# A change to a kernel

A Trainium2 kernel in raw Bass. Each change is traced through the code before it is run; then its result is given, and at the end why.

## The inputs

From the reference program:

~~~python
D_MODEL = 1024
BATCH = 1
SEQ = 1024
DEPTH = 4
DEC_BATCH = 8
DEC_SEQ = 1
PAST_LEN = 1024
PAGE_SIZE = 128
N_MIXERS = 3
N_RET = (DEPTH + 2) // 3
N_DIFF = (DEPTH + 1) // 3
N_LRU = DEPTH // 3
RET_HEADS = 4
RET_DK = 256
RET_DV = 512
RET_QK = RET_HEADS * RET_DK
RET_V = RET_HEADS * RET_DV
RET_CHUNK = 128
DIFF_HEADS = 8
DIFF_DK = 64
DIFF_DV = 2 * DIFF_DK
DIFF_QK = DIFF_HEADS * 2 * DIFF_DK
DIFF_V = DIFF_HEADS * DIFF_DV
Q_BLOCK = 128
LRU_WIDTH = 1536
LRU_BLOCKS = 12
LRU_BW = LRU_WIDTH // LRU_BLOCKS
CONV_W = 4
LRU_C = 8.0
NORM_EPS = 1e-6
kernel_name = 'hybrid_ret_diffattn_rglru_step'
~~~

The reference program's inputs, by name, type and shape:

~~~text
x_prompt: float32 [1, 1024, 1024]
x_sample: float32 [8, 1, 1024]
state_ret: float32 [2, 8, 4, 256, 512]
cache_k: float32 [1, 80, 128, 8, 128]
cache_v: float32 [1, 80, 128, 8, 128]
page_table: int32 [8, 8]
state_lru_h: float32 [1, 8, 1536]
state_lru_conv: float32 [1, 8, 3, 1536]
norm_g: float32 [4, 1024]
ret_w_in: float32 [2, 1024, 6144]
ret_w_out: float32 [2, 2048, 1024]
diff_w_in: float32 [1, 1024, 4096]
diff_q_gain: float32 [1, 64]
diff_k_gain: float32 [1, 64]
diff_lam_q1: float32 [1, 64]
diff_lam_k1: float32 [1, 64]
diff_lam_q2: float32 [1, 64]
diff_lam_k2: float32 [1, 64]
diff_sub_gain: float32 [1, 128]
diff_w_out: float32 [1, 1024, 1024]
lru_w_in: float32 [1, 1024, 3072]
lru_conv_w: float32 [1, 4, 1536]
lru_conv_b: float32 [1, 1536]
lru_wa: float32 [1, 12, 128, 128]
lru_ba: float32 [1, 1536]
lru_wx: float32 [1, 12, 128, 128]
lru_bx: float32 [1, 1536]
lru_lambda: float32 [1, 1536]
lru_w_out: float32 [1, 1536, 1024]
~~~

## The kernel

This version passes the check below. Parts that the changes do not touch are left out, as marked.

~~~python
from contextlib import ExitStack
import math
import numpy as np
import concourse.bass as bass
from concourse import mybir
P = 128
D_MODEL = 1024
SEQ = 1024
NS = 8
T = SEQ + NS
KT = D_MODEL // P
CHUNKS = [(0, 384), (384, 384), (768, 264)]
NC_ = len(CHUNKS)
WMAX = 384
NBLK = SEQ // P
# ... lines 16 to 22 left out
DH, DV = 8, 128
# ... lines 24 to 38 left out
def constants():
    ident = np.eye(P, dtype=np.float32)
# ... lines 41 to 53 left out
    return {"c_ident": ident, "c_ret": ret, "c_dist": dist, "c_sdist": sdist}
class Chain:
    def __init__(self, eng, sem):
        self.eng, self.sem, self.n, self.off = eng, sem, 0, 0
    def link(self, ins):
        self.n += 1
        ins.then_inc(self.sem, 1)
        self.eng.wait_ge(self.sem, self.n + self.off)
    def loop(self, i, start, per):
        self.at, self.per = self.n, per
        self.off = (i - start) * per
    def done(self, rounds):
        assert self.n - self.at == self.per, (self.n - self.at, self.per)
        self.n = self.at + self.per * rounds
        self.off = 0
class Pos:
    def __init__(self, base, i=0, per=0):
        self.base, self.i, self.per = base, i, per
    def at(self, k):
        return self.base + k if self.per == 0 else self.i * self.per + (self.base + k)
    def half(self, k):
# ... lines 75 to 77 left out
        self.ap, self.size, self.at = ap, size, 0
    def take(self, *shape):
        n = int(np.prod(shape))
        assert self.at + n <= self.size, f"arena: {self.at + n} of {self.size}"
        v = self.ap[:, self.at:self.at + n]
        self.at += n
        names = "abcd"[:len(shape)]
        if len(shape) > 1:
            kw = {names[i]: shape[i] for i in range(1, len(shape))}
            v = v.rearrange(f"p ({' '.join(names)}) -> p {' '.join(names)}", **kw)
        return v
# ... lines 89 to 94 left out
def trunk(nc, A, LAYERS=4):
    ctx = ExitStack()
    with ctx:
        def sb(name, shape, dt=F32):
            return ctx.enter_context(nc.sbuf_tensor(name, shape, dt))
        def sem(name):
            return ctx.enter_context(nc.semaphore(name))
# ... lines 102 to 107 left out
        ident, ones = sb("ident", [P, P]), sb("ones", [P, P])
        ss = sb("ss", [P, T])
        rst = sb("rst", [P, WMAX])
# ... lines 111 to 117 stand in the diff
        on_d = nc.dram_tensor("scratch_on", (2 * KT, P, T), F32, kind="Internal").ap()
        g_d = nc.dram_tensor("scratch_g", (2 * KT, P, T), F32, kind="Internal").ap()
        def arena():
            return Arena(arena_t[:, :], ASZ)
# ... lines 122 to 138 left out
        held = {x: sem(f"held_{x}") for x in ("sp", "pe", "dve")}
        def hold(eng, x):
            eng.sem_inc(held[x], 1)
        def w_block(w, row0, kt, col0):
            return w[row0:row0 + kt * P, :].rearrange("(k p) n -> p k n", p=P)[:, :, bass.ds(col0, P)]
        def load_w(sp, raw, j, src, kt=KT):
# ... lines 145 to 147 left out
        def split_hi(act, unit, raw, j, kt=KT):
            act.wait_ge(w_loaded[j % 2], raw.half(j) * 16 + 16)
            act.wait_ge(unit_ps, ps_val(unit.at(j), 2) - 2 * NC_)
            act.activation(Wh[:, j % 2, 0:kt * P], wraw[:, j % 2, 0:kt * P], ACT.Copy).then_inc(w_hi, 1)
# ... lines 152 to 183 left out
        def fill_parts(act, dve, pool, f, c):
            c0, w = CHUNKS[c]
            for k in range(FILL_K[f]):
                n = fill_tiles(f, c) + k
                if act is not None:
# ... lines 189 to 191 left out
                    act.activation(Hh[:, k, c0:c0 + w], hraw[:, n % 2, 0:w], ACT.Copy).then_inc(h_hi, 1)
# ... lines 193 to 269 left out
        def square_act(act, unit, j, m, c, sqb, sqn):
# ... lines 271 to 274 left out
            act.activation(sqb[:, (j + c) % 2, 0:w], x, ACT.Square).then_inc(sq_done, 1)
        al = arena()
# ... lines 277 to 283 left out
        def input_sp(sp):
            sp.sem_inc(raw_free, CR)
            sp.dma_start(ident[:, :], A["c_ident"]).then_inc(const_ld, 16)
# ... lines 287 to 296 left out
        def input_pe(pe):
            pe.wait_ge(const_ld, 32)
            nc.tensor.transpose(bank[6][:, 0:32], ngr[0:32, :], ident[0:32, 0:32]).then_inc(const_tr, 1)
# ... lines 300 to 318 left out
        def input_act(act):
            for c in range(NC_):
                c0, w = CHUNKS[c]
                for b in input_blocks(c):
                    act.wait_ge(xin_ps, 2 * b + 1)
                    act.activation(*input_evac(b, 0), ACT.Copy).then_inc(xin_a, 1)
                act.wait_ge(xin_a, input_blocks(c)[-1] + 1)
                act.wait_ge(xin_d, input_blocks(c)[-1] + 1)
                for k in range(KT):
# ... lines 328 to 330 left out
                    act.activation(sqb0[:, n % 2, 0:w], xT[:, k, c0:c0 + w], ACT.Square).then_inc(sq_done, 1)
# ... lines 332 to 357 left out
        def output_parts(layers):
# ... lines 359 to 378 left out
            def act_(act):
                for b in range(NBLK + 1):
# ... lines 381 to 383 left out
                    act.activation(*evac(b, 0), ACT.Copy).then_inc(y_a, 1)
# ... lines 385 to 399 left out
        al = arena()
# ... lines 401 to 428 left out
        def rsqrt(dve, ch, x, scale, y, t, last_sem=None):
            a = t[:, 0:1] if len(t.shape) == 2 else t[:, 0, :]
            b = t[:, 1:2] if len(t.shape) == 2 else t[:, 1, :]
            ch.link(nc.vector.tensor_scalar(a, x, scale, EPS, ALU.mult, ALU.add))
            ch.link(nc.vector.tensor_scalar(b.bitcast(I32), a.bitcast(I32), 1, None, ALU.logical_shift_right))
            ch.link(nc.vector.tensor_scalar(y.bitcast(I32), b.bitcast(I32), -1.0, float(0x5F3759DF),
                                            ALU.mult, ALU.add))
            for n in range(3):
                ch.link(nc.vector.tensor_tensor(b, y, y, ALU.mult))
                ch.link(nc.vector.scalar_tensor_tensor(b, b, -0.5, a, ALU.mult, ALU.mult))
                step = nc.vector.scalar_tensor_tensor(y, b, 1.5, y, ALU.add, ALU.mult)
                if n < 2 or last_sem is None:
                    ch.link(step)
                else:
                    step.then_inc(last_sem, 1)
# ... lines 444 to 448 left out
        def prior(n):
            return n + 1
        def done(n):
            return n + 2
        def ret_sp(sp, lay):
# ... lines 454 to 460 left out
            def head(h):
                sp.wait_ge(r_fo, h + (RH * j_ + 1))
                sp.dma_start(hc, A["c_ret"][bass.ds(h, 1), :, :].rearrange("a p n -> (a p) n")).then_inc(r_hc, 16)
# ... lines 464 to 494 left out
        def out_sp(sp, lay, wout, U, R, fills, stage_wait, loaded=0, after=None, late_wait=None):
# ... lines 496 to 611 left out
        def ret_pe(pe, lay):
            f = FILL_AT[lay]
            with pe.Fori(0, RH) as h:
                unit, raw, n1, n8, ntr = ret_places(lay, h)
                for s in range(36):
                    j, c = divmod(s, NC_)
                    unit_chunk(pe, unit, j, c, f)
                    if 1 <= s <= 18:
# ... lines 620 to 622 left out
                        pe.wait_ge(r_te, prior(ntr.at(s - 1)))
# ... lines 624 to 630 left out
                    if 0 <= t - 2 < NBLK:
                        r = t - 2
                        pe.wait_ge(r_on, done(n8.at(r)))
                        pe.wait_ge(r_te, prior(ntr.at(18 + r)))
# ... lines 635 to 637 left out
                    if 0 <= t - 1 < NBLK:
# ... lines 639 to 642 left out
                        pe.wait_ge(r_on, prior(n8.at(r)))
                        pe.wait_ge(r_su, prior(n8.at(r)))
# ... lines 645 to 655 left out
                    if 0 <= t - 2 < NS:
                        b = t - 2
                        pe.wait_ge(r_sd, prior(n8.at(min(t, NBLK))))
# ... lines 659 to 665 left out
                    if 0 <= t < NBLK:
                        if t == 0:
                            pe.wait_ge(unit_ev, ev_val(unit.at(7), 2))
                        pe.wait_ge(r_sd, prior(n8.at(t)))
# ... lines 670 to 673 left out
                    if 0 <= t - 1 < NS:
                        b = t - 1
                        pe.wait_ge(r_sn, prior(n8.at(b)))
# ... lines 677 to 684 left out
        def ret_act(act, lay):
            j_ = lay // 3
            with act.Fori(0, RH) as h:
                unit, raw, n1, n8, ntr = ret_places(lay, h)
                n2, n4, n6 = (Pos(x * RH * j_, h, x) for x in (2, 4, 6))
                for s in range(36):
# ... lines 691 to 696 left out
                    if j < 2:
                        if s == 0:
                            act.wait_ge(r_fo, prior(n1.at(0)))
                        act.activation(kT[:, j, c0:c0 + w], src, ACT.Copy, scale=RDK ** -0.5).then_inc(unit_ev, 1)
                    elif j < 6:
                        act.wait_ge(r_tr, done(ntr.at(s - 2)))
                        act.activation(kvc[:, s % 2, 0:w], src, ACT.Copy).then_inc(unit_ev, 1)
                    elif j < 8:
                        act.activation(qT[:, j - 6, c0:c0 + w], src, ACT.Copy).then_inc(unit_ev, 1)
# ... lines 706 to 713 left out
                    for b in (range(4) if s == 12 else [t] if 4 <= t < NS else []):
                        act.wait_ge(r_sst[b % 4], n2.at(b // 4) * 16 + 16)
                        act.wait_ge(r_so, prior(n8.at(0)) if b < 4 else done(n8.at(b - 4)))
# ... lines 717 to 728 left out
                    if 0 <= t - 1 < NBLK:
                        r = t - 1
                        act.wait_ge(r_o, done(n8.at(r)))
                        act.wait_ge(r_rs, prior(n8.at(r)))
                        act.activation(sqj[:, :], OB[:, :], ACT.Square, accum_out=osq[:, 0:1]).then_inc(r_sq, 1)
                    if 0 <= t - 1 < NS:
# ... lines 735 to 738 left out
                        act.activation(sx, sx, ACT.Copy, scale=gam).then_inc(r_sg, 1)
                    if 0 <= t - 1 < NBLK:
# ... lines 741 to 743 left out
                        act.activation(onb[:, :], OB[:, :], ACT.Copy, scale=o_r[:, 0:1]).then_inc(r_on, 1)
                    if 0 <= t - 2 < NS:
                        b = t - 2
                        act.wait_ge(r_sn, done(n8.at(b)))
                        act.dma_start(A["ret_state_sample"][j_, b, bass.ds(h, 1), :, :]
                                      .rearrange("a (x p) v -> p (a x) v", p=P), sring[:, b % 4, :, :])\
                           .then_inc(r_sst[b % 4], 16)
                    if t == 9:
                        act.wait_ge(r_su, done(n8.at(7)))
                        act.dma_start(A["ret_state_prompt"][j_, 0, bass.ds(h, 1), :, :]
                                      .rearrange("a (x p) v -> p (a x) v", p=P), St[:, :, :]).then_inc(r_S_st, 16)
                act.wait_ge(r_fo, done(n1.at(0)))
                act.dma_start(on_d[bass.ds(h * 4, 4), :, SEQ:T].rearrange("d p t -> p d t"), so[:, :, :])\
                   .then_inc(r_os_st, 16)
        def ret_dve(dve, ch, lay):
            with dve.Fori(0, RH) as h:
                unit, raw, n1, n8, ntr = ret_places(lay, h)
                ch.loop(h, 0, RCH)
                for s in range(36):
# ... lines 763 to 779 left out
                    if 0 <= t - 1 < NBLK:
# ... lines 781 to 786 left out
                        else:
                            dve.wait_ge(r_su, prior(n8.at(r)))
# ... lines 789 to 792 left out
                        dve.wait_ge(r_on, prior(n8.at(r)))
                        rsqrt(dve, ch, osq[:, 0:1], 1.0 / RDV, o_r[:, 0:1], nt1, r_rs)
                    if 0 <= t < NBLK:
# ... lines 796 to 799 left out
                        nc.vector.tensor_tensor(qdT[:, t % 2, :, :], qT[:, :, t * P:(t + 1) * P],
                                                qdec.rearrange("p (x n) -> p x n", x=1).to_broadcast([P, 2, P]),
# ... lines 802 to 816 left out
                    if t == 11:
                        dve.wait_ge(r_fin, done(n1.at(0)))
                        rsqrt(dve, ch, SC[:, 160:160 + NS], 1.0 / RDV, rs_s[:, :], nt)
                        nc.vector.tensor_tensor(so[:, :, :], so[:, :, :],
                                                rs_s[:, :].rearrange("p (x n) -> p x n", x=1).to_broadcast([P, 4, NS]),
# ... lines 822 to 830 left out
        al = arena()
        qf, kf = al.take(SEQ), al.take(SEQ)
        qtk, ktk = al.take(TX), al.take(TX)
        vf = al.take(NBLK, DV)
        strip = al.take(SEQ)
        sc2 = al.take(2, 2, SEQ)
        pT = al.take(2, NBLK, P)
# ... lines 838 to 845 stand in the diff
        lamv = sc2[:, 0, 0, 0:256].rearrange("p (a d) -> p a d", a=4)
        lam2, negl = al.take(2), al.take(1)
        ptab = al.take(NS * PAGES)
# ... lines 849 to 851 left out
        stok, sbt = al.take(2, PAGES, NS), al.take(PAGES)
        pTs = al.take(9 * NS)
        sself, smx, snm, sl, sef = (al.take(2) for _ in range(5))
# ... lines 855 to 862 stand in the diff
        SCB = psum[:, 2:4, :].rearrange("p a n -> p (a n)")
        QB = psum[:, 6:8, :].rearrange("p a n -> p (a n)")
        SSC = [SCB, QB]
        d_ld, d_tab, d_pk, d_set = sem("d_ld"), sem("d_tab"), sem("d_pk"), sem("d_set")
        d_tr, d_te = sem("d_tr"), sem("d_te")
# ... lines 868 to 870 left out
        d_qb = sem("d_qb")
        d_kld, d_vld = sems("d_kld", 2), sems("d_vld", 2)
        d_ku, d_vu = sem("d_ku"), sem("d_vu")
# ... lines 874 to 885 stand in the diff
        COLS = (0, 1, 3, 2)
        SLABS = {5: [0], 6: [1, 2], 7: [3, 4], 8: [5], 9: [6, 7]}
        T1_AT = {1: [0], 2: [1], 3: [2], 4: [3], 5: [4], 6: [5], 10: [9], 11: [10, 11]}
        EARLY = 5
# ... lines 890 to 895 stand in the diff
                if attn:
                    out += [("V", x) for x in V_AT.get(s, [])]
                if attn and 1 <= s <= 8:
                    out += [("B", s - 1, x) for x in range((s - 1) // 4 + 1)]
# ... lines 900 to 907 stand in the diff
        DN0, DN = len(diff_uses(True, False)), len(diff_uses(True, True))
        class Round:
            def __init__(self, i, proj, attn, dyn):
                uses = diff_uses(proj, attn)
                self.i, self.proj, self.attn = i, proj, attn
# ... lines 913 to 916 left out
                self.p1, self.p4, self.p8, self.p16 = (pos(-x, x) for x in (1, 4, 8, 16))
                self.base = Pos(DN0 - DN, i, DN) if dyn else Pos(0 if i == 0 else DN0 + (i - 1) * DN)
                self.tr = lambda *use: self.base.at(uses.index(use))
        def diff_rounds(eng, body, ch=None):
            body(Round(0, True, False, False))
            with eng.Fori(1, DH) as i:
                if ch is not None:
                    ch.loop(i, 1, DCH_PER)
                body(Round(i, True, True, True))
            if ch is not None:
                ch.done(DH - 1)
            body(Round(DH, False, True, False))
        def diff_sp(sp):
# ... lines 930 to 932 left out
            def slab(cache, ring, ld, used, n8, h, b):
                sp.wait_ge(used, n8.at(b) + 1)
                hold(sp, "sp")
                for p in range(PAGES):
# ... lines 937 to 940 left out
                    sp.dma_start(ring[:, b % 2, p * P:(p + 1) * P],
                                 cache[0, bass.ds(reg, 1), :, bass.ds(h, 1), :].rearrange("a t c d -> (a t) (c d)"))\
                      .then_inc(ld[b % 2], 16)
            def body(r, last_proj=False):
                i = r.i
                for what, x in (("V", 0), ("V", 1), ("K", 0), ("K", 1), ("W", 2), ("V", 2), ("W", 3), ("V", 3), ("V", 4), ("V", 5), ("V", 6), ("N", 0), ("V", 7), ("K", 2), ("K", 3), ("K", 4), ("K", 5), ("K", 6), ("N", 1), ("K", 7)):
                    if what == "V" and r.attn:
                        slab(A["cache_v"], vring, d_vld, d_vu, r.p8, i - 1, x)
# ... lines 949 to 962 left out
            with nc.allow_non_contiguous_dma(reason="a gain by partition"):
                sp.dma_start(sgf, A["diff_sub_gain"].rearrange("a d -> d a")).then_inc(d_ld, 16)
            sp.dma_start(gqb, A["diff_q_gain"].to_broadcast([P, 64])).then_inc(d_ld, 16)
            sp.dma_start(gkb, A["diff_k_gain"].to_broadcast([P, 64])).then_inc(d_ld, 16)
            for x, name in enumerate(("diff_lam_q1", "diff_lam_k1", "diff_lam_q2", "diff_lam_k2")):
                sp.dma_start(lamv[:, x, :], A[name].to_broadcast([P, 64])).then_inc(d_ld, 16)
# ... lines 969 to 972 left out
            with sp.Fori(1, DH - 1) as i:
                body(Round(i, True, True, True))
            body(Round(DH - 1, True, True, False), True)
            body(Round(DH, False, True, False))
            out_sp(sp, 1, wout, UNIT_AT[1] + 32, RAW_AT[1] + 32, [(4, 0)], diff_stage_wait, loaded=2,
                   after=lru_setup_sp if LAYERS > 2 else None)
# ... lines 979 to 985 stand in the diff
            sp.wait_ge(d_sfo, done(DH - 1))
            sp.wait_ge(d_te, done(DN0 + (DH - 1) * DN + len(diff_uses(False, True)) - 1))
        def diff_pe(pe):
            def body(r):
                def bank_free(*use):
                    pe.wait_ge(d_te, prior(r.tr(*use)))
                def scores(t, m):
                    pe.wait_ge(d_mx, prior(r.p16.at(2 * t + m)))
# ... lines 994 to 998 left out
                    last.then_inc(d_sc, 1)
                def probs(tb, half):
                    bank_free("B", tb, half)
                    for y in range(min(4, tb + 1 - 4 * half)):
                        b = 4 * half + y
                        last = nc.tensor.transpose(DTR[:, y * P:(y + 1) * P], sc2[:, tb % 2, 0, b * P:(b + 1) * P],
                                                   ident[:, :])
                    last.then_inc(d_tr, 1)
                for s in range(12):
                    if r.attn and s < NBLK:
                        if s == 0:
                            pe.wait_ge(d_te, r.base.at(0) + 1)
                        scores(s, 0)
                    for x in V_AT.get(s, []) if r.attn else []:
                        pe.wait_ge(d_vld[x % 2], (r.p4.at(x // 2) * PAGES) * 16 + 16 * PAGES)
                        bank_free("V", x)
                        for p in range(PAGES):
                            last = nc.tensor.matmul(DTR[:, 0:1], vring[:, x % 2, p * P:(p + 1) * P],
                                                    pTs[:, p * NS + x:p * NS + x + 1], start=(p == 0),
                                                    stop=(p == PAGES - 1))
                        last.then_inc(d_tr, 1)
                    if r.proj:
                        unit_chunk(pe, r.unit, s // NC_, s % NC_, FILL_AT[1], ks=range(0, KT // 2))
                    if r.attn and 1 <= s <= NBLK:
                        pe.wait_ge(d_pc, done(r.p8.at(s - 1)))
                        probs(s - 1, 0)
                    if r.attn and s < NBLK:
                        scores(s, 1)
                    if r.attn and NBLK // 2 < s <= NBLK:
                        probs(s - 1, 1)
                    if r.proj:
                        unit_chunk(pe, r.unit, s // NC_, s % NC_, FILL_AT[1], ks=range(KT // 2, KT))
                        for x in T1_AT.get(s, []):
# ... lines 1032 to 1034 left out
                            bank_free("T1", x)
                            for b, w in blocks_of(cs):
                                o = b * P - c0
                                last = nc.tensor.transpose(DTR[0:w, o:o + P], hraw[:, x % 2, o:o + w], ident[:, :])
                            last.then_inc(d_tr, 1)
                        if s == QB_AT:
                            pe.wait_ge(d_qs, done(r.n2.at(0)))
                            for b in range(NS):
                                last = nc.tensor.matmul(QB[:, b * P:(b + 1) * P],
                                                        ident[0:NS, b:b + 1].to_broadcast([NS, P]),
                                                        qtk[0:NS, SEQ:TX], start=True, stop=True)
                            last.then_inc(d_qb, 1)
                        if s in T2_AT:
                            x = (8, 9).index(s)
                            pe.wait_ge(d_kn, done(r.n2.at(x)))
                            for half in range(2):
                                bank_free(T2_AT[s], half)
                                for y in range(4):
                                    b = 4 * half + y
                                    last = nc.tensor.transpose(DTR[:, y * P:(y + 1) * P],
                                                               (qtk, ktk)[x][:, b * P:(b + 1) * P], ident[:, :])
                                last.then_inc(d_tr, 1)
                    if r.attn and 1 <= s <= NBLK:
                        tb = s - 1
                        pe.wait_ge(d_te, done(r.tr("B", tb, tb // 4)))
                        pe.wait_ge(d_on, prior(r.p8.at(tb)))
                        for b in range(tb + 1):
# ... lines 1062 to 1071 stand in the diff
                        nc.tensor.matmul(DTR[:, 0:NS], ones[:, :], osq2, start=True, stop=True).then_inc(d_tr, 1)
                    if r.proj and s == 9:
                        if r.attn:
                            pe.wait_ge(d_mx, done(r.p16.at(15)))
                        pe.wait_ge(d_sb, done(r.n1.at(0)))
                        hold(pe, "pe")
                        for m in range(2):
                            for p in range(PAGES):
                                last = nc.tensor.transpose(SSC[m][0:NS, p * P:(p + 1) * P], stok[:, m, p, :],
                                                           ident[:, :])
                        last.then_inc(d_st, 1)
                if r.proj:
                    pe.wait_ge(d_spc, done(r.n1.at(0)))
                    bank_free("P")
                    hold(pe, "pe")
                    for p in range(PAGES):
                        nc.tensor.transpose(DTR[:, p * NS:(p + 1) * NS], es[0:NS, 0, p * P:(p + 1) * P],
                                            ident[0:NS, 0:NS])
                    nc.tensor.matmul(DTR[:, 64:72], ones[0:NS, :], diagw[0:NS, :], start=True, stop=True)\
                      .then_inc(d_tr, 1)
            diff_rounds(pe, body)
            out_pe(pe, 1, UNIT_AT[1] + 32, [(4, 0)], LAST == 1)
        def diff_act(act):
# ... lines 1095 to 1098 left out
            def t1_copy(r, x):
# ... lines 1100 to 1103 left out
                act.wait_ge(d_tr, done(r.tr("T1", x)))
# ... lines 1105 to 1109 left out
                if cs == 2:
                    rows = {0: qtk[0:NS, SEQ:TX], 1: ktk[0:NS, SEQ:TX], 3: vs8[0:NS, :]}[js]
                    act.activation(rows, DTR[0:NS, 256:384], ACT.Copy)
                if x == 11:
                    act.activation(vsf, hraw[:, 1, 256:264], ACT.Copy)
                act.activation(dst[:, c0:c0 + nb * P], DTR[:, 0:nb * P], ACT.Copy).then_inc(d_te, 1)
                if x in (2, 5):
                    act.wait_ge(d_te, done(r.tr("T1", x)))
                    act.sem_inc(d_t3, 1)
            def body(r):
                i = r.i
                def g_store(c):
                    c0, w = CHUNKS[c]
                    act.wait_ge(unit_ev, ev_val(r.unit.at(2), c))
                    act.dma_start(g_d[bass.ds(i, 1), :, c0:c0 + w].rearrange("a p t -> (a p) t"),
                                  dgst[:, c % 2, 0:w]).then_inc(d_gst[c % 2], 16)
                for s in range(12):
                    j, c = divmod(s, NC_)
                    c0, w = CHUNKS[c]
                    for x in V_AT.get(s, []) if r.attn else []:
                        act.wait_ge(d_tr, done(r.tr("V", x)))
                        if x == 0:
                            act.wait_ge(d_sst, r.p1.at(0) * 16 + 16)
                        act.activation(osm[:, x:x + 1], DTR[:, 0:1], ACT.Copy).then_inc(d_te, 1)
                        act.sem_inc(d_vu, 1)
                    if r.attn and 1 <= s <= NBLK:
                        tb = s - 1
                        for half in range(tb // 4 + 1):
                            act.wait_ge(d_tr, done(r.tr("B", tb, half)))
# ... lines 1139 to 1149 stand in the diff
                        for m in range(2):
                            act.activation(sc2[:, s % 2, m, 0:W], sc2[:, s % 2, m, 0:W], ACT.Exp,
                                           bias=nm2[:, s % 2, m:m + 1], accum_out=l2[:, s % 2, m:m + 1]).then_inc(d_ex, 1)
                    if r.proj:
# ... lines 1154 to 1157 left out
                        if j != 2:
                            if s == 9:
                                act.wait_ge(unit_ev, ev_val(r.unit.at(2), 2))
                            if s < 2:
                                act.wait_ge(d_tr, r.base.at(0) + 1)
                            else:
                                act.wait_ge(d_tr, done(r.tr("T1", {9: 5, 10: 5}.get(s, s - 2))))
                            act.activation(hraw[:, s % 2, 0:w], src, ACT.Copy).then_inc(unit_ev, 1)
                        else:
                            act.wait_ge(d_gst[c % 2], (r.n1.at(0) if c == 1 else r.n2.at(c // 2)) * 16 + 16)
                            act.activation(dgst[:, c % 2, 0:w], src, ACT.Tanh, scale=0.5).then_inc(d_th, 1)
# ... lines 1169 to 1173 left out
                        if s in T2_AT:
                            dst = (qf, kf)[(8, 9).index(s)]
                            for half in range(2):
                                act.wait_ge(d_tr, done(r.tr(T2_AT[s], half)))
                                act.activation(dst[:, half * 512:(half + 1) * 512], DTR[:, :], ACT.Copy)\
                                   .then_inc(d_te, 1)
                        if s == 9:
                            act.wait_ge(d_kn, done(r.n2.at(1)))
                            act.dma_start(A["k_rows_prompt"][0, 0, :, bass.ds(i, 1), :]
                                          .rearrange("(b p) a d -> p b (a d)", p=P),
                                          ktk[:, 0:SEQ].rearrange("p (b d) -> p b d", b=NBLK)).then_inc(d_kst, 16)
                            act.dma_start(A["k_rows_sample"][0, :, 0, bass.ds(i, 1), :].rearrange("b a d -> b (a d)"),
# ... lines 1186 to 1200 stand in the diff
                            act.activation(es[0:NS, m, :], SSC[m][0:NS, :], ACT.Exp, bias=snm[0:NS, m:m + 1],
                                           accum_out=sl[0:NS, m:m + 1])
                        for m in range(2):
# ... lines 1204 to 1206 left out
                    if r.attn and s == 10:
                        act.wait_ge(d_sfo, done(r.p1.at(0)))
                        act.dma_start(on_d[bass.ds(i - 1, 1), :, SEQ:T].rearrange("a p t -> (a p) t"), osm)\
                           .then_inc(d_sst, 16)
                if r.proj:
                    t1_copy(r, 11)
                    act.wait_ge(d_te, done(r.tr("T1", 11)))
                    act.dma_start(A["v_rows_prompt"][0, 0, :, bass.ds(i, 1), :]
                                  .rearrange("(b p) a d -> p b (a d)", p=P), vf).then_inc(d_vst, 16)
                    act.dma_start(A["v_rows_sample"][0, :, 0, bass.ds(i, 1), :].rearrange("b a d -> b (a d)"),
# ... lines 1217 to 1223 stand in the diff
            pk = ppk[0:1, :].bitcast(I32).rearrange("o (b x) -> o b x", b=NS)
            ch.link(nc.vector.tensor_copy(pk, ids[:, :, 0:PAGES:3]))
            for y in (1, 2):
# ... lines 1227 to 1238 left out
            nc.vector.tensor_scalar(sgf, sgf, 1.0 - LAM_INIT, None, ALU.mult)
# ... lines 1240 to 1244 left out
            def max_scores(r, t, m):
                W = (t + 1) * P
                dve.wait_ge(d_sc, done(r.p16.at(2 * t + m)))
                if m == 0 and t >= 2:
                    dve.wait_ge(d_tr, done(r.tr("B", t - 2, (t - 2) // 4)))
                hold(dve, "dve")
                nc.vector.tensor_tensor_reduce(
                    out=sc2[:, t % 2, m, 0:W], in0=SCB[:, 0:W], in1=strip[:, SEQ - W:SEQ], scale=1.0,
                    scalar=-1e30, op0=ALU.add, op1=ALU.max, accum_out=mx2[:, t % 2, m:m + 1]).then_inc(d_mx, 1)
            def combine(r, tb):
# ... lines 1255 to 1261 stand in the diff
                                               sc2[:, tb % 2, 0, 0:W], ALU.mult, ALU.add).then_inc(d_pc, 1)
            def norm(r, x):
                dve.wait_ge(d_ns, done(r.n2.at(x)))
# ... lines 1265 to 1268 left out
                dve.wait_ge(d_kn, prior(r.n2.at(x)))
                rsqrt(dve, ch, rsk, 1.0 / 64, rsn, ktmp, d_nn)
            def body(r):
                if r.attn:
                    ch.link(nc.vector.tensor_scalar(strip, strip, 0.5, None, ALU.mult))
                if r.proj:
                    ch.link(nc.vector.tensor_scalar(sbt, sbt, 0.5, None, ALU.mult))
                for s in range(12):
                    if r.attn and s < NBLK:
# ... lines 1278 to 1291 stand in the diff
                        nc.vector.tensor_scalar(nm2[:, s % 2, :], mx2[:, s % 2, :], -1.0, None, ALU.mult)\
                          .then_inc(d_nm, 1)
                    if r.attn and s == 8:
                        dve.wait_ge(d_te, done(r.tr("V", 7)))
# ... lines 1296 to 1298 left out
                    if r.proj:
                        if 6 <= s <= 8:
                            c = s - 6
                            w = CHUNKS[c][1]
                            dve.wait_ge(d_th, done(r.n3.at(c)))
# ... lines 1304 to 1307 left out
                    if r.attn and EARLY <= s < NBLK:
                        combine(r, s)
                    if r.proj:
# ... lines 1311 to 1317 left out
                        for b in SLABS.get(s, []):
# ... lines 1319 to 1321 left out
                            ch.link(nc.vector.tensor_tensor(
# ... lines 1323 to 1325 left out
                                .to_broadcast([P, PAGES, P]), ALU.mult))
# ... lines 1327 to 1330 left out
                        if s in NORM_AT:
                            norm(r, NORM_AT.index(s))
                        if s == 9:
                            for m in range(2):
                                last = nc.vector.tensor_tensor(stok[:, m, :, :], stok[:, m, :, :],
                                                               sbt.rearrange("p (g a) -> p g a", a=1)
                                                               .to_broadcast([P, PAGES, NS]), ALU.add)
                            last.then_inc(d_sb, 1)
                    if r.proj and s == 10:
# ... lines 1340 to 1346 left out
                        ch.link(nc.vector.reciprocal(sl[0:NS, :], sl[0:NS, :]))
                        ch.link(nc.vector.tensor_tensor(sl[0:NS, 1:2], sl[0:NS, 1:2], negl[0:NS, :], ALU.mult))
                        nc.vector.tensor_scalar(es[0:NS, 1, :], es[0:NS, 1, :], sl[0:NS, 1:2], None, ALU.mult)
                        ch.link(nc.vector.tensor_scalar(wself[0:NS, :], sef[0:NS, 1:2], sl[0:NS, 1:2], None, ALU.mult))
                        ch.link(nc.vector.scalar_tensor_tensor(wself[0:NS, :], sef[0:NS, 0:1], sl[0:NS, 0:1],
                                                               wself[0:NS, :], ALU.mult, ALU.add))
# ... lines 1353 to 1358 stand in the diff
                        dve.wait_ge(d_te, done(r.tr("F")))
                        rsqrt(dve, ch, fsum, 1.0 / DV, ors, ont)
                        nc.vector.scalar_tensor_tensor(osm, osm, sgf, ors, ALU.mult, ALU.mult).then_inc(d_sfo, 1)
                if r.proj:
                    dve.wait_ge(d_tr, done(r.tr("P")))
                    nc.vector.tensor_copy(pTs, DTR[:, 0:72]).then_inc(d_te, 1)
                    dve.wait_ge(d_te, done(r.tr("P")))
            diff_rounds(dve, body, ch)
            out_dve(dve, ch, 1, UNIT_AT[1] + 32, [(4, 0)], LAST == 1, 0.5)
        def diff_pool(pool):
            with pool.Fori(0, DH) as h:
                unit, n2, n4 = Pos(UNIT_AT[1], h, 4), Pos(0, h, 2), Pos(0, h, 4)
                for j in range(4):
                    split_lo(pool, unit, j + 1)
                    if j in (0, 1):
# ... lines 1374 to 1376 left out
                        pool.wait_ge(d_nr, prior(n2.at(j)))
# ... lines 1378 to 1380 left out
                        for x, (ga_, ge) in enumerate(((16, 18), (0, 16))):
                            part = g3[:, ga_:ge, :]
                            pool.tensor_tensor(part, part, rsn[:, ga_:ge].rearrange("p (g a) -> p g a", a=1)
                                               .to_broadcast([P, ge - ga_, 64]), ALU.mult).then_inc(d_ng, 1)
                            pool.wait_ge(d_ng, done(n4.at(2 * j + x)))
                            pool.tensor_tensor(part, part, gain.rearrange("p (a d) -> p a d", a=1)
                                               .to_broadcast([P, ge - ga_, 64]), ALU.mult).then_inc((d_qs, d_kn)[x], 1)
# ... lines 1388 to 1391 left out
        al = arena()
        xpad = al.take(3 + SEQ)
        xcv, gtr, gti, ga, gm, hb, lg, pb = (al.take(T) for _ in range(8))
        al.at = LRU_STAGE + 2 * KT * WMAX
# ... lines 1396 to 1417 left out
        def store_states(sp, n):
            sp.wait_ge(l_pr, n + 2)
            sp.dma_start(on_d[bass.ds(n, 1), :, :].rearrange("a p t -> (a p) t"), pb).then_inc(l_hst, 16)
        def gates(sp, n, slot):
            for x, name in enumerate(("lru_wa", "lru_wx")):
                sp.dma_start(wax[:, slot, x, :], A[name][0, bass.ds(n, 1), :, :].rearrange("a c d -> (a c) d"))\
# ... lines 1424 to 1457 left out
        def lru_pe(pe):
# ... lines 1459 to 1463 left out
            def block(n, slot, pair):
                unit, n1, n2, n3, n6 = lru_at(n)
                for s in range(6):
                    unit_chunk(pe, unit, s // NC_, s % NC_, LF)
                    if s == 4:
# ... lines 1469 to 1471 left out
                        pe.wait_ge(l_tg, prior(n6.at(0)))
# ... lines 1473 to 1487 left out
        def lru_act(act):
            act.wait_ge(l_z, 1)
            act.activation(sp_[1], sp_[1], ACT.Exp).then_inc(l_z, 1)
            def block(n):
                unit, n1, n2, n3, n6 = lru_at(n)
                def g_tanh(c):
                    c0, w = CHUNKS[c]
                    act.wait_ge(unit_ps, ps_val(unit.at(1), c))
                    act.wait_ge(l_pr, prior(n1.at(0)))
                    act.activation(lg[:, c0:c0 + w], unit_bank(1, c)[:, 0:w], ACT.Tanh, scale=0.5).then_inc(l_th, 1)
                split_hi(act, unit, unit, 1)
                act.wait_ge(l_xc, prior(n1.at(0)))
                for c in range(NC_):
# ... lines 1501 to 1505 left out
                    act.activation(xpad[:, 3 + c0:3 + c0 + wp], unit_bank(0, c)[:, 0:wp], ACT.Copy).then_inc(unit_ev, 1)
# ... lines 1507 to 1516 left out
                act.wait_ge(l_h, prior(n1.at(0)))
                act.activation(ga, gtr, ACT.Exp, scale=lp[:, LNY:LNY + 1], bias=lp[:, LNY:LNY + 1])
                act.activation(gtr, gtr, ACT.Tanh, scale=lp[:, LY:LY + 1], bias=lp[:, LY:LY + 1]).then_inc(l_at, 1)
                g_tanh(2)
                act.wait_ge(l_m, done(n1.at(0)))
                act.activation(gm, gm, ACT.Sqrt, scale=0.25).then_inc(l_sq, 1)
# ... lines 1523 to 1540 left out
        def lru_dve(dve, ch):
# ... lines 1542 to 1563 left out
            def block(n):
# ... lines 1565 to 1601 left out
                dve.wait_ge(l_pr, prior(n1.at(0)))
# ... lines 1603 to 1610 left out
                ch.link(nc.vector.tensor_copy(lout[:, bass.ds(n, 1), :].rearrange("p a c -> p (a c)"), lo))
# ... lines 1612 to 1690 left out
_OUTS = (("y_prompt", (1, SEQ, D_MODEL)), ("y_sample", (NS, 1, D_MODEL)),
         ("ret_state_prompt", (2, 1, RH, RDK, RDV)), ("ret_state_sample", (2, NS, RH, RDK, RDV)),
         ("k_rows_prompt", (1, 1, SEQ, DH, DV)), ("v_rows_prompt", (1, 1, SEQ, DH, DV)),
         ("k_rows_sample", (1, NS, 1, DH, DV)), ("v_rows_sample", (1, NS, 1, DH, DV)),
         ("lru_h_prompt", (1, 1, LRU_W)), ("lru_conv_prompt", (1, 1, 3, LRU_W)),
         ("lru_h_sample", (1, NS, LRU_W)), ("lru_conv_sample", (1, NS, 3, LRU_W)))
def kernel(**inputs):
    import numpy as _np
# ... lines 1699 to 1705 stand in the diff
        arrays[f"in_{name}"] = a
        A[name] = nc.dram_tensor(f"in_{name}", a.shape, _mybir.dt.from_np(a.dtype), kind="ExternalInput").ap()
    for name, shape in _OUTS:
# ... lines 1709 to 1712 left out
~~~

## The check

Each version is built for the chip and then run in the instruction-level simulator with its race detector on. The run must end, and the outputs must be finite and agree with the reference within bounds. A version can fail by a data race, a semaphore race, a deadlock, NaN or inf, wrong values, a read of memory that it has not written, or a refusal by the build. The simulator fills memory that was never written with NaN and refuses most reads of bytes that still belong to an earlier tile.

## Change 1, to the kernel above

~~~diff
--- before.py
+++ after.py
@@ -111,7 +111,7 @@
         hraw = sb("hraw", [P, 2, WMAX])
         ng = sb("ng", [P, 4, KT])
         eps_t = sb("eps_t", [P, 1])
-        ASZ = 19808
+        ASZ = 23648
         arena_t = sb("arena", [P, ASZ])
         psum = ctx.enter_context(nc.psum_tensor("psum", [P, 8, 512], F32))
         bank = [psum[:, i, :] for i in range(8)]
@@ -838,8 +838,8 @@
         kring, vring = al.take(2, PG), al.take(2, PG)
         prod = al.take(TX)
         dgst = al.take(2, WMAX)
-        donst = al.take(2, P)
-        donb, junk = al.take(P), al.take(P)
+        donst, dall = al.take(2, 512), al.take(NBLK, P)
+        junk = al.take(P)
         vs8 = al.take(P)
         gqb, gkb = al.take(64), al.take(64)
         sgf = al.take(1)
@@ -855,8 +855,8 @@
         wself, diagw = al.take(1), al.take(NS)
         vsf, osm, osq2, fsum, ors, ont = (*(al.take(NS) for _ in range(5)), al.take(2, NS))
         mx2, nm2, l2 = al.take(2, 2), al.take(2, 2), al.take(2, 2)
-        rl0, ratio = al.take(2), al.take(1)
-        dsq, dx, drs, rnt = al.take(1), al.take(1), al.take(1), al.take(2)
+        rl8, ratio = al.take(NBLK), al.take(1)
+        dsq, dx, drs, rnt = al.take(NBLK), al.take(NBLK), al.take(NBLK), al.take(2, NBLK)
         es = sc2[:, 0, :, :]
         nsq = [ss[:, 0:SEQ], rst[:, 0:P]]
         DTR, DOB = bank[4], bank[5]
@@ -874,12 +874,12 @@
         d_sb, d_st, d_snm, d_sex, d_spc = sem("d_sb"), sem("d_st"), sem("d_snm"), sem("d_sex"), sem("d_spc")
         d_ssq, d_sfo = sem("d_ssq"), sem("d_sfo")
         d_sc, d_mx, d_nm, d_ex, d_pc = sem("d_sc"), sem("d_mx"), sem("d_nm"), sem("d_ex"), sem("d_pc")
-        d_o, d_sq, d_rs, d_on = sem("d_o"), sem("d_sq"), sem("d_rs"), sem("d_on")
+        d_o, d_rs, d_on = sem("d_o"), sem("d_rs"), sem("d_on")
         d_th = sem("d_th")
         d_gst, d_ost = sems("d_gst", 2), sems("d_ost", 2)
         d_kst, d_vst, d_sst, d_rows = sem("d_kst"), sem("d_vst"), sem("d_sst"), sem("d_rows")
         CREDITS += [(x, 1) for x in (d_qs, d_t3, d_ns, d_nr, d_nn, d_ng, d_tr, d_te, d_kn, d_qb, d_sb, d_st, d_snm, d_sex, d_spc, d_ssq, d_sfo,
-                                     d_sc, d_mx, d_nm, d_ex, d_pc, d_o, d_sq, d_rs, d_on, d_th)]
+                                     d_sc, d_mx, d_nm, d_ex, d_pc, d_o, d_rs, d_on, d_th)]
         CREDITS += [(x, 2) for x in (d_ku, d_vu)]
         CREDITS += [(x, 16) for x in (*d_gst, *d_ost, d_kst, d_vst, d_sst, d_rows)]
         Q0, K0, G0, V0 = 0, 3, 6, 9
@@ -890,6 +890,7 @@
         NORM_AT, QB_AT = (4, 7), 5
         V_AT = {0: [0], 1: [1], 2: [2], 3: [3], 4: [4], 5: [5], 6: [6], 7: [7]}
         T2_AT = {8: "T2q", 9: "T2k"}
+        D_AT = (10, 11)
         def diff_uses(proj, attn):
             out = []
             for s in range(12):
@@ -900,8 +901,8 @@
                 if proj:
                     out += [("T1", x) for x in T1_AT.get(s, [])]
                     out += [(T2_AT[s], x) for x in range(2) if s in T2_AT]
-                if attn and 2 <= s <= 9:
-                    out.append(("D", s - 2))
+                if attn and s in D_AT:
+                    out.append(("D", D_AT.index(s)))
                 if attn and s == 9:
                     out.append(("F",))
             return out + [("P",)] * proj
@@ -979,7 +980,7 @@
         def diff_stage_wait(sp, lay):
             for x in range(2):
                 sp.wait_ge(d_gst[x], 16 * DH * (2 - x) + 16)
-                sp.wait_ge(d_ost[x], 16 * 4 * DH + 16)
+                sp.wait_ge(d_ost[x], 16 * DH + 16)
             for x in (d_kst, d_vst, d_sst):
                 sp.wait_ge(x, 16 * DH + 16)
             sp.wait_ge(d_rows, 32 * DH + 16)
@@ -1062,10 +1063,13 @@
                             last = nc.tensor.matmul(DOB[:, 0:P], pT[:, tb % 2, b, :], vf[:, b, :], start=(b == 0),
                                                     stop=(b == tb))
                         last.then_inc(d_o, 1)
-                    if r.attn and 2 <= s <= 9:
-                        pe.wait_ge(d_on, done(r.p8.at(s - 2)))
-                        bank_free("D", s - 2)
-                        nc.tensor.transpose(DTR[:, 0:P], donb, ident[:, :]).then_inc(d_tr, 1)
+                    if r.attn and s in D_AT:
+                        half = D_AT.index(s)
+                        pe.wait_ge(d_rs, done(r.p1.at(0)))
+                        bank_free("D", half)
+                        for y in range(4):
+                            last = nc.tensor.transpose(DTR[:, y * P:(y + 1) * P], dall[:, 4 * half + y, :], ident[:, :])
+                        last.then_inc(d_tr, 1)
                     if r.attn and s == 9:
                         pe.wait_ge(d_ssq, done(r.p1.at(0)))
                         bank_free("F")
@@ -1139,11 +1143,6 @@
                             nb = min(4, tb + 1 - 4 * half)
                             act.activation(pT[:, tb % 2, 4 * half:4 * half + nb, :].rearrange("p b t -> p (b t)"),
                                            DTR[:, 0:nb * P], ACT.Copy).then_inc(d_te, 1)
-                    if r.attn and 2 <= s <= 9:
-                        act.wait_ge(d_rs, done(r.p8.at(s - 2)))
-                        if s > 2:
-                            act.wait_ge(d_tr, done(r.tr("D", s - 3)))
-                        act.activation(donb, DOB[:, 0:P], ACT.Copy, scale=drs).then_inc(d_on, 1)
                     if r.attn and s < NBLK:
                         W = (s + 1) * P
                         act.wait_ge(d_nm, done(r.p8.at(s)))
@@ -1186,15 +1185,16 @@
                                           ktk[0:NS, SEQ:TX]).then_inc(d_rows, 16)
                     if r.attn and 1 <= s <= NBLK:
                         act.wait_ge(d_o, done(r.p8.at(s - 1)))
-                        act.activation(junk, DOB[:, 0:P], ACT.Square, accum_out=dsq).then_inc(d_sq, 1)
-                    if r.attn and 2 <= s <= 9:
-                        tb = s - 2
-                        act.wait_ge(d_tr, done(r.tr("D", tb)))
-                        act.wait_ge(d_ost[tb % 2], r.p4.at(tb // 2) * 16 + 16)
-                        act.activation(donst[:, tb % 2, :], DTR[:, 0:P], ACT.Copy, scale=sgf).then_inc(d_te, 1)
-                        act.wait_ge(d_te, done(r.tr("D", tb)))
-                        act.dma_start(on_d[bass.ds(i - 1, 1), :, tb * P:(tb + 1) * P].rearrange("a p t -> (a p) t"),
-                                      donst[:, tb % 2, :]).then_inc(d_ost[tb % 2], 16)
+                        act.activation(junk, DOB[:, 0:P], ACT.Square, accum_out=dsq[:, s - 1:s])
+                        act.activation(dall[:, s - 1, :], DOB[:, 0:P], ACT.Copy).then_inc(d_on, 1)
+                    if r.attn and s in D_AT:
+                        half = D_AT.index(s)
+                        act.wait_ge(d_tr, done(r.tr("D", half)))
+                        act.wait_ge(d_ost[half], r.p1.at(0) * 16 + 16)
+                        act.activation(donst[:, half, :], DTR[:, :], ACT.Copy, scale=sgf).then_inc(d_te, 1)
+                        act.wait_ge(d_te, done(r.tr("D", half)))
+                        act.dma_start(on_d[bass.ds(i - 1, 1), :, half * 512:(half + 1) * 512]
+                                      .rearrange("a p t -> (a p) t"), donst[:, half, :]).then_inc(d_ost[half], 16)
                     if r.proj and s == 10:
                         act.wait_ge(d_snm, done(r.n1.at(0)))
                         for m in range(2):
@@ -1217,7 +1217,7 @@
                                   vs8[0:NS, :]).then_inc(d_rows, 16)
             diff_rounds(act, body)
             out_act(act, 1, UNIT_AT[1] + 32, RAW_AT[1] + 32, [(4, 0)], LAST == 1)
-        DCH_PER = 183
+        DCH_PER = 94
         def diff_dve(dve, ch):
             dve.wait_ge(d_tab, 16)
             ids = ptab[0:1, :].bitcast(I32).rearrange("o (b p) -> o b p", b=NS)
@@ -1255,7 +1255,7 @@
                 W = (tb + 1) * P
                 dve.wait_ge(d_ex, done(r.p16.at(2 * tb + 1)))
                 ch.link(nc.vector.reciprocal(ratio, l2[:, tb % 2, 1:2]))
-                nc.vector.reciprocal(rl0[:, tb % 2:tb % 2 + 1], l2[:, tb % 2, 0:1])
+                nc.vector.reciprocal(rl8[:, tb:tb + 1], l2[:, tb % 2, 0:1])
                 ch.link(nc.vector.tensor_tensor(ratio, ratio, l2[:, tb % 2, 0:1], ALU.mult))
                 ch.link(nc.vector.tensor_tensor(ratio, ratio, negl, ALU.mult))
                 nc.vector.scalar_tensor_tensor(sc2[:, tb % 2, 0, 0:W], sc2[:, tb % 2, 1, 0:W], ratio,
@@ -1278,14 +1278,6 @@
                         max_scores(r, s, 0)
                     if r.attn and 1 <= s <= EARLY:
                         combine(r, s - 1)
-                    if r.attn and 2 <= s <= 9:
-                        tb = s - 2
-                        dve.wait_ge(d_sq, done(r.p8.at(tb)))
-                        d0 = rl0[:, tb % 2:tb % 2 + 1]
-                        ch.link(nc.vector.scalar_tensor_tensor(dx, dsq, d0, d0, ALU.mult, ALU.mult))
-                        dve.wait_ge(d_on, prior(r.p8.at(tb)))
-                        rsqrt(dve, ch, dx, 1.0 / DV, drs, rnt)
-                        nc.vector.tensor_tensor(drs, drs, d0, ALU.mult).then_inc(d_rs, 1)
                     if r.attn and s < NBLK:
                         max_scores(r, s, 1)
                         dve.wait_ge(d_mx, done(r.p16.at(2 * s + 1)))
@@ -1353,6 +1345,14 @@
                         nc.vector.tensor_scalar(diagw[0:NS, :], ident[0:NS, 0:NS], wself[0:NS, :], None, ALU.mult)
                         nc.vector.scalar_tensor_tensor(es[0:NS, 0, :], es[0:NS, 0, :], sl[0:NS, 0:1], es[0:NS, 1, :],
                                                        ALU.mult, ALU.add).then_inc(d_spc, 1)
+                    if r.attn and s == 9:
+                        dve.wait_ge(d_on, done(r.p8.at(7)))
+                        ch.link(nc.vector.tensor_tensor(dx, dsq, rl8, ALU.mult))
+                        ch.link(nc.vector.tensor_tensor(dx, dx, rl8, ALU.mult))
+                        rsqrt(dve, ch, dx, 1.0 / DV, drs, rnt)
+                        ch.link(nc.vector.tensor_tensor(drs, drs, rl8, ALU.mult))
+                        nc.vector.tensor_tensor(dall, dall, drs.rearrange("p (b a) -> p b a", a=1)
+                                                .to_broadcast([P, NBLK, P]), ALU.mult).then_inc(d_rs, 1)
                     if r.attn and s == 9:
                         dve.wait_ge(d_tr, done(r.tr("F")))
                         nc.vector.tensor_copy(fsum, DTR[:, 0:NS]).then_inc(d_te, 1)
@@ -1699,7 +1699,7 @@
     import concourse.bacc as _bacc
     from concourse import mybir as _mybir
     from concourse.bass_utils import run_bass_kernel_spmd as _run
-    nc = _bacc.Bacc("TRN2", target_bir_lowering=False, num_devices=1)
+    nc = _bacc.Bacc("TRN2", target_bir_lowering=False, num_devices=1, dynamic_dma_scratch_size=1024)
     arrays, A = {}, {}
     for name, value in {**inputs, **constants()}.items():
         a = _np.ascontiguousarray(value)
~~~

### Trace

1. The diff, in order.
 - `ASZ` goes from 19808 to 23648.
 - `donst` becomes (2, 512), `dall` (8, 128) replaces `donb`, and `junk` stays.
 - `rl0` becomes `rl8` (8). `dsq`, `dx` and `drs` become 8 wide, and `rnt` becomes (2, 8).
 - `d_sq` goes, also from `CREDITS`.
 - `D_AT = (10, 11)` is new. `diff_uses` lists two D uses of bank 4 (`DTR`) at s=10 and s=11, in place of eight at s=2..9.
 - `diff_stage_wait` has a new `d_ost` total.
 - PE transposes four `dall` blocks per half.
 - ACT loses the scaled `donb` copy, gains an unscaled copy into `dall`, and stores halves of 512 columns.
 - `DCH_PER` goes from 183 to 94. `combine` writes `rl8`. DVE normalises once, at s=9.
 - `dynamic_dma_scratch_size=1024` is passed to the builder.

2. Space. The arena gains 3840 fp32 = 15360 bytes per partition. The Trainium skill's SBUF page gives a 16 KiB descriptor scratch; 16384 - 1024 = 15360, which pays for the growth exactly. Inside the arena, the donst/donb/junk group goes from 512 to 2176 (+1664), `rl8` adds 6, the three statistics add 21 and `rnt` adds 14. That is 1705 in all, under 3840. Whether a Pool DMA needs the larger scratch depends on lines left out; the printed `diff_pool` issues none.

3. Chain count. Each old D step had one link for `dx` plus `rsqrt` with no `last_sem`: 3 + 3*3 = 12. That is 13 per block and 104 for eight. The new block has 2 + 12 + 1 = 15 links. 183 - 104 + 15 = 94 agrees with `DCH_PER`, so the assertion in `done` is content.

4. Shapes. `rsqrt` has `a = t[:, 0:1] if len(t.shape) == 2 else t[:, 0, :]`. With `rnt` as [P, 2, 8], both a and b are [P, 8], matching `dx` and `drs`. The multiply of `dall` takes `drs` broadcast to [P, 8, 128]. The PE transposes fill `DTR[:, 0:512]`, 2048 bytes, which is one bank. All are legal operands.

5. Are the DOB readers ordered with the next writer? PE at block tb waits `prior(r.p8.at(tb))` on `d_on`, so all copies up to tb-1 have fired. The copy follows the Square on the same ACT queue, which is strict FIFO and reads the same bank. DVE waits `d_on` for block 7 before reading `dsq` and `dall`. The last `rl8` write is at s=7, with chained instructions after it. The value is O * rsqrt(sum(O^2) * rl^2 / DV + EPS) * rl, the same formula as before.

6. Store totals. `d_ost[half]` is waited at `r.p1.at(0) * 16 + 16`: 16 in round 1 from the credit, 32 in round 2. Eight rounds give 16*8 + 16, as `diff_stage_wait` asks. `d_rs` fires once per round and PE waits `done(r.p1.at(0))`. These agree.

7. Order of uses of DTR in a dynamic round (proj and attn both true). `diff_uses` appends T1, T2, D, F within each s. At s=9 come B(7, ...) and F, among others. At s=10 come T1(9) and D(0). At s=11, `T1_AT[11] = [10, 11]`, so the order is T1(10), T1(11), D(1), then P after the loop. PE issues in the same order, since its T1 loop stands in `if r.proj` before the new D block. Indices and PE order match.

8. Does ACT evacuate in that order too? Let T1(11) have index q, so D(1) has q+1. PE before D(1) runs `bank_free("D", half)`, that is `d_te >= base + q + 2`. With the initial credit of one, this needs every use through q evacuated, T1(11) included. Each use increments `d_te` once. Who evacuates T1(11)? The printed ACT code does it after the s loop: `if r.proj: t1_copy(r, 11)`, followed by `act.wait_ge(d_te, done(r.tr("T1", 11)))`. `t1_copy` holds the increment for that use.

9. ACT inside the loop at s=11 now meets `if r.attn and s in D_AT` with half=1 and runs `act.wait_ge(d_tr, done(r.tr("D", half)))`, that is `d_tr >= base + q + 3`. This stands in the loop body, before the post-loop `t1_copy(r, 11)`. So ACT waits for PE's D(1) transpose, and that transpose waits for `d_te` from a T1(11) copy which ACT has not reached.

10. Can something else break the cycle? The in-loop `t1_copy` calls are in lines left out (1169 to 1173). A second evacuation of T1(11) there would add one `d_te` too many each round and upset the `base` accounting of a passing kernel, so the printed post-loop call is the one. DVE evacuates F and P only; P comes after D(1) on PE. No other engine increments `d_te` for this use. In the old code D ended at s=9, with no D wait at s=11, so ACT reached the post-loop copy freely.

11. Which rounds? Round 0 has attn false, so D is absent and it completes. Round 1, the first trip of `eng.Fori(1, DH)`, has both flags and is the first to meet the cycle. The last round has proj false and would be safe, but is never reached. At s=10, D(0) needs T1(9) evacuated; where ACT copies T1(9) is left out, so that place stays open, though a fault there would also be a wait cycle.

12. Does anything fail before this? In round 1, s=1..8 use `dall`, `dsq` and `junk` under the `d_on` ordering of step 5. At s=9 the DVE block needs `d_on` of block 7, which ACT gives at s=8, and PE's F does not depend on D. `dall` is fully written before the multiply. `d_sq` has no printed user left.

13. Weighing. Space, chain counts, shapes, store totals and DOB ordering hold. The one certain fault is the cycle between PE at D(1) and ACT at s=11 in round 1: PE waits on `d_te` for T1(11), and ACT waits on `d_tr` for D(1) before copying T1(11). It needs no unlucky schedule. The forecast is a hang, with the smaller scratch a distant second risk.

Verdict before the run: it deadlocks (chance of passing: 4 in 100).

### Result

The version deadlocked.

~~~text
DeadlockException: Deadlock detected!
simulate(): machine quiescent with 15 timeline(s) still parked — deadlock:
  Core 0: PE waits for ACT, ACT waits for PE.
  The program has branches, so an instruction said to be still to come may never run.
  Core 0: PE is stuck at I-9334 (Matmult, kernel.py:1071): d_te (Sem169) is 49 and must be >= 50. ACT I-15766 (Activation, kernel.py:1137) adds 1 on each pass of its loop, and ACT is stuck in that loop at I-16159; 59 more instructions would add to it.
  Core 0: ACT is stuck at I-16159 (EventSemaphore, just before kernel.py:1194): d_tr (Sem168) is 50 and must be >= 51. PE I-8491 (Matmult, kernel.py:1017) adds 1 on each pass of its loop, and PE is stuck in that loop at I-9334; 59 more instructions would add to it.
  Core 0: DVE is stuck at I-19794 (TensorCopy, kernel.py:1364): d_tr (Sem168) is 
~~~

## Trying a fix

Steps 8 and 9 found it: PE at line 1071 (`d_te` 49, needs 50) waits for T1(11), use 48; ACT before 1194 (`d_tr` 50, needs 51) waits for D(1), use 49. ACT must copy T1(11) before its s=11 D wait. The DVE line is cut.

~~~diff
--- before.py
+++ after.py
@@ -1188,4 +1188,6 @@
                         act.activation(junk, DOB[:, 0:P], ACT.Square, accum_out=dsq[:, s - 1:s])
                         act.activation(dall[:, s - 1, :], DOB[:, 0:P], ACT.Copy).then_inc(d_on, 1)
+                    if r.proj and s == 11:
+                        t1_copy(r, 11)
                     if r.attn and s in D_AT:
                         half = D_AT.index(s)
@@ -1210,5 +1212,4 @@
                            .then_inc(d_sst, 16)
                 if r.proj:
-                    t1_copy(r, 11)
                     act.wait_ge(d_te, done(r.tr("T1", 11)))
                     act.dma_start(A["v_rows_prompt"][0, 0, :, bass.ds(i, 1), :]
~~~

ACT now evacuates T1(11), then D(1), the order of `diff_uses` and of PE. T1(11) itself needs only T1(10), likely copied in the left-out lines of the same pass. No count, chain link or byte changes, and round 0 keeps its order. D(0) already passed in round 1. Later faults, such as the last D copy meeting the output stage or the smaller scratch, remain possible but look unlikely. Chance of passing: 85 in 100.

The patched version passed the check.

The run confirms that the copy of T1(11) before the wait for D(1) cures the deadlock; the patched version was not run on a chip. It adds no order beyond what PE's own sequence on `DTR` demands, and keeps the whole change. The two hunks are one move of a call. Moving ACT's D(1) block behind the post-loop copy was another place. In the forecast, "needs only T1(10)" is false: T1(11) also reads `hraw[:, 1]`, which ACT fills at s=11. The copy of T1(10) stands in left-out lines, but the `d_te` value of 49 shows that it was made before ACT stopped at its wait for D(1).

## Why change 1 failed

The rule comes from the code: a use of `DTR` may start only when ACT or DVE has evacuated the use before it, so each evacuating engine has to reach its copies in the order of `diff_uses`. Before the change the last D stood at s=9, so no D wait came between the s=11 transposes and the post-loop copy. A chip would hang too: neither semaphore can rise, as the code shows (not run on a chip).

The trace in hindsight. The forecast of a hang was right, by the real cause. Steps 8 and 9 decided it.

Step 7 is false in "At s=9 come B(7, ...)": `1 <= s <= 8` with `s - 1` places B(7) at s=8, and s=9 holds T2k and F. The verdict is untouched.

Step 10 inferred that left-out ACT lines hold no second T1(11) copy; the `d_te` value of 49 bears it out. Step 11 left T1(9) before D(0) open; 49 shows both evacuated. The smaller scratch of steps 2 and 13 also stands in the patched version, so it does not fail this check.

To carry over. When a use of a shared PSUM bank moves to another step, compare the producer's order of uses with the order in which each evacuating engine reaches its copies, including copies placed after the loop.
